# A change to a kernel

A Trainium2 kernel in raw Bass. Each change is traced through the code before it is run; then its result is given, and at the end why.

## The inputs

From the reference program:

~~~python
D_MODEL = 1024
BATCH = 1
SEQ = 128
DEPTH = 1
DEC_BATCH = 1
DEC_SEQ = 1024
PAST_LEN = 128
GRID_W = 64
H_A = 8
N_A = 64
D_A = H_A * N_A
H_B = 8
N_B = 64
D_B = H_B * N_B
LORA_W = 64
LORA_A = 64
LORA_G = 128
D_A_COLS = 3 * D_A + LORA_W + LORA_A + LORA_G
D_IN = D_A_COLS + 3 * D_B
WIN_R = 8
WIN_C = 16
N_EXPERTS = 16
EC_FACTOR = 2
D_EXPERT = 2816
RMS_EPS = 1e-6
GN_EPS = 64e-5
ATTN_SCALE = N_B ** -0.5
NEG_INF = -1e30
kernel_name = 'hybrid_rwkv7_natten_ec_diffusion_step'
_drawn_inputs = setup_inputs
def setup_inputs(seed: int = 0) -> dict:
    key = jax.random.key(seed)
    ks = jax.random.split(key, 40)
    nrm = lambda i, shape, s: jax.random.normal(ks[i], shape, jnp.float32) * s
    return {
        'x_prompt': nrm(0, (BATCH, SEQ, D_MODEL), 1.0),
        'x_sample': nrm(1, (DEC_BATCH, DEC_SEQ, D_MODEL), 1.0),
        'cache_na_k': nrm(2, (DEC_BATCH, DEPTH, PAST_LEN, H_B, N_B), 1.0),
        'cache_na_v': nrm(3, (DEC_BATCH, DEPTH, PAST_LEN, H_B, N_B), 1.0),
        'state_rwkv': nrm(4, (DEC_BATCH, DEPTH, 2, H_A, N_A, N_A), 0.5),
        'c': nrm(5, (DEC_BATCH, D_MODEL), 1.0),
        'c_ctx': nrm(6, (D_MODEL,), 1.0),
        'final_norm_g': 1.0 + nrm(7, (D_MODEL,), 0.05),
        'norm1_g': 1.0 + nrm(8, (DEPTH, D_MODEL), 0.05),
        'norm2_g': 1.0 + nrm(9, (DEPTH, D_MODEL), 0.05),
        'w_mod': nrm(10, (DEPTH, D_MODEL, 6 * D_MODEL), D_MODEL ** -0.5),
        'b_mod': nrm(11, (DEPTH, 6 * D_MODEL), 0.01),
        'w_in': nrm(12, (DEPTH, D_MODEL, D_IN), D_MODEL ** -0.5),
        'mu_prev': jax.random.uniform(ks[13], (DEPTH, D_A_COLS), jnp.float32, 0.0, 0.5),
        'mu_next': jax.random.uniform(ks[14], (DEPTH, D_A_COLS), jnp.float32, 0.0, 0.5),
        'w0': nrm(15, (DEPTH, 2, D_A), 0.5),
        'w_up': nrm(16, (DEPTH, 2, LORA_W, D_A), LORA_W ** -0.5),
        'a0': nrm(17, (DEPTH, 2, D_A), 0.5),
        'a_up': nrm(18, (DEPTH, 2, LORA_A, D_A), LORA_A ** -0.5),
        'g_up': nrm(19, (DEPTH, LORA_G, D_A), LORA_G ** -0.5),
        'k_k': 0.85 + nrm(20, (DEPTH, D_A), 0.05),
        'k_a': 1.0 + nrm(21, (DEPTH, D_A), 0.05),
        'r_k': nrm(22, (DEPTH, H_A, N_A), 0.1),
        'gn_g': 1.0 + nrm(23, (DEPTH, D_A), 0.05),
        'gn_b': nrm(24, (DEPTH, D_A), 0.01),
        'rpb': nrm(25, (DEPTH, H_B, 2 * WIN_R - 1, 2 * WIN_C - 1), 0.1),
        'w_out': nrm(26, (DEPTH, D_MODEL, D_MODEL), D_MODEL ** -0.5),
        'router': nrm(27, (DEPTH, D_MODEL, N_EXPERTS), D_MODEL ** -0.5),
        'e_gate': nrm(28, (DEPTH, N_EXPERTS, D_MODEL, D_EXPERT), D_MODEL ** -0.5),
        'e_up': nrm(29, (DEPTH, N_EXPERTS, D_MODEL, D_EXPERT), D_MODEL ** -0.5),
        'e_down': nrm(30, (DEPTH, N_EXPERTS, D_EXPERT, D_MODEL), D_EXPERT ** -0.5),
    }
def setup_inputs(seed=0):
    import zlib
    import numpy as np
    out = dict(_drawn_inputs(seed))
    spreads = {}
    factors = {'state_rwkv': 6.437, 'b_mod': 2.846, 'gn_g': 2.879, 'gn_b': 23.551, 'rpb': 3.77}
    for name, (base, spread) in spreads.items():
        noise = np.random.default_rng([zlib.crc32(name.encode()), seed]).standard_normal(out[name].shape)
        drawn = base * np.exp(spread * noise) if base else spread * noise
        out[name] = __import__('jax').numpy.asarray(drawn.astype(out[name].dtype))
    for name, factor in factors.items():
        out[name] = (out[name] * factor).astype(out[name].dtype)
    return out
~~~

## The kernel

This version passes the check below. Parts that the changes do not touch are left out, as marked.

~~~python
from contextlib import ExitStack
import concourse.bass as bass
from concourse import mybir
F32 = mybir.dt.float32
BF16 = mybir.dt.bfloat16
I32 = mybir.dt.int32
U32 = mybir.dt.uint32
ALU = mybir.AluOpType
ACT = mybir.ActivationFunctionType
AX = mybir.AxisListType
P = 128
D = 1024
KD = D // P
NS = 1024
NP = 128
NT = NS + NP
TILES = NT // P
CH = 64
CHUNKS = NT // CH
HEADS = 8
HN = 64
DA = HEADS * HN
PAIRS = HEADS // 2
# ... lines 24 to 38 left out
DECAY = 0.6065306597126334
# ... lines 40 to 42 left out
SH1, SC1, GT1, SH2, SC2, GT2 = range(6)
AHEAD = 4
RAW_WIDTH, SAMPLE, PROMPT = NT + 3, 1, NS + 2
# ... lines 46 to 51 left out
        self.bank = [ctx.enter_context(nc.psum_tensor(f"bank{i}", [P, 512], F32)) for i in range(8)]
    def sb(self, name, shape, dt=F32, ctx=None):
        return (ctx or self.ctx).enter_context(self.nc.sbuf_tensor(name, shape, dt))
    def sem(self, name):
        self.sems.append(self.nc.alloc_semaphore(name))
        return self.sems[-1]
# ... lines 58 to 66 left out
    def __init__(self, eng, sem, chip=None):
        self.eng, self.sem, self.base, self.count, self.chip = eng, sem, 0, 0, chip
# ... lines 69 to 82 left out
    return bass.AP(tensor=ap.tensor, offset=row * P, ap=[[P, n], [1, P]])
def head(K, A):
# ... lines 85 to 91 left out
    with ctx:
        def sb(name, shape, dt=F32):
            return K.sb("h_" + name, shape, dt, ctx=ctx)
        def sem(name):
            return K.sem("h_" + name)
# ... lines 97 to 107 left out
        xt = [sb(f"x{i}", [P, D]) for i in range(TILES)]
# ... lines 109 to 111 left out
        bank = K.bank
        rows_in, bias_in, bias_0 = sem("rows_in"), sem("bias_in"), sem("bias_zeroed")
        w_in = [sem(f"w_in{i}") for i in range(WB)]
        x_in = [sem(f"x_in{i}") for i in range(TILES)]
# ... lines 116 to 120 left out
        sq_ok, ms_ok, rt_ok, rc_ok, xn_ok = (sem(n) for n in ("sumsq", "meansq", "root", "recip", "xn_ok"))
# ... lines 122 to 127 left out
        with nc.Block() as block:
            @block.sync
            def _(sp):
# ... lines 131 to 137 left out
                for i in range(TILES):
                    src = A["x_sample"][0, i * P:(i + 1) * P, :] if i < 8 else A["x_prompt"][0, :, :]
                    sp.dma_start(xt[i][:, :], src).then_inc(x_in[i], 16)
# ... lines 141 to 147 left out
                for i in range(2):
                    c = (BLK + i) * P
                    sp.dma_start(K.wblk[i][:, :, :], w_in_v[:, :, c:c + P]).then_inc(wl_in[i], 16)
# ... lines 151 to 156 left out
                sp.dma_start(K.wblk[0][:, :, :], w_in_v[:, :, DA:DA + P]).then_inc(wk_in, 16)
                slabs(GROUPS * KD - 2, GROUPS * KD)
                for g in range(GROUPS):
                    sp.wait_ge(mod_ok, g + 1)
                    for j in range(CT):
                        part, k = 2 * g + j // 2, 4 * (j % 2)
# ... lines 163 to 196 left out
            def _(act):
                for name, row, n, src in (
# ... lines 199 to 203 left out
                    act.dma_start(vrows[row:row + n, :], rows_view(A[name], n, src)).then_inc(rows_in, 16)
                act.wait_ge(vec_ok, 1)
                nc.scalar.activation(sig[:, :], K.vecT[:, V_C:V_C + 16], ACT.Sigmoid).then_inc(sig_ok, 1)
                def squares(i):
                    act.wait_ge(x_in[i], 16)
                    nc.scalar.activation(junk[i % 2][:, :], xt[i][:, :], ACT.Square,
                                         accum_out=ss[:, 0, i:i + 1]).then_inc(sq_ok, 1)
# ... lines 211 to 221 left out
                act.wait_ge(a_ok, TILES)
                for k in range(4, 8):
                    for s, at, n in ((0, 0, NS), (1, NS, NP)):
                        last = nc.scalar.activation(K.hT[:, k, at:at + n], K.hT[:, k, at:at + n], ACT.Identity,
                                                    scale=K.s1[:, k, s:s + 1], bias=K.modT[:, SH1 * 8 + k, s:s + 1])
# ... lines 227 to 236 left out
            def _(dve):
# ... lines 238 to 246 left out
                def normalise(i):
                    dve.wait_ge(sq_ok, i + 1)
                    V.tensor_scalar(ss[:, 2, i:i + 1], ss[:, 0, i:i + 1], 1.0 / D, EPS, ALU.mult,
                                    ALU.add).then_inc(ms_ok, 1)
# ... lines 251 to 255 left out
                    V.tensor_scalar(xn[i % 2][:, :], xt[i][:, :], ss[:, 3, i:i + 1], None, ALU.mult).then_inc(xn_ok, 1)
                def biased(g):
                    dve.wait_ge(mm_ok, g + 1)
                    V.tensor_tensor(mod[:, g, :], bank[6 + g % 2][:, :], bias[:, g, :], ALU.add).then_inc(mod_ok, 1)
# ... lines 260 to 275 left out
                dve.wait_ge(d_ok, TILES)
# ... lines 277 to 314 left out
            def _(pe):
                pe.wait_ge(rows_in, 16 * 14)
# ... lines 317 to 360 left out
def rwkv(K, A):
# ... lines 362 to 369 left out
    with ctx:
        def sb(name, shape, dt=F32):
            return K.sb("r_" + name, shape, dt, ctx=ctx)
        HD, TABW = HEADS * (2 * WR - 1), P
        wblk = K.wblk
# ... lines 375 to 398 left out
        Z, U, S, SK, ST = (sb(n, [P, 2, HN]) for n in ("Z", "U", "S", "SK", "ST"))
        HS = [slice(h * HN, (h + 1) * HN) for h in range(2)]
        bank = K.bank
        def sem(name):
            return K.sem("r_" + name)
# ... lines 404 to 411 left out
        sq_ok, norm_ps, nroot_ok, nrs_ok = (sem(n) for n in ("ksq_ok", "norm_psum", "norm_root", "norm_recip"))
# ... lines 413 to 442 left out
        with nc.Block() as block:
            @block.sync
            def _(sp):
# ... lines 446 to 455 left out
                def receptance_weights(p):
                    sp.dma_start(wblk[1][:, :, :], w_in_v[:, :, p * P:(p + 1) * P]).then_inc(w_in[1], 16)
# ... lines 458 to 464 left out
                sp.dma_start(bass.AP(tensor=K.dram["spread"].tensor, offset=0,
                                     ap=[[TABW, HD], [HD * TABW, GRID], [1, TABW]]),
                             prow[:, :].unsqueeze(1).broadcast_to([HD, GRID, TABW])).then_inc(spread_ok, 16)
                for p in range(PAIRS):
# ... lines 469 to 472 left out
                    sp.dma_start(wblk[0][:, :, :], w_in_v[:, :, p * P + 2 * DA:p * P + 2 * DA + P]).then_inc(w_in[0], 16)
# ... lines 474 to 480 left out
                    else:
                        for i in range(2):
                            c = ACOLS + (2 - i) * DA
                            sp.dma_start(wblk[i][:, :, :], w_in_v[:, :, c:c + P]).then_inc(w_in[i], 16)
# ... lines 485 to 490 left out
                sp.wait_ge(w_in[0], 16 * (2 * PAIRS))
                sp.wait_ge(w_in[1], 16 * (PAIRS + 1))
            @block.tensor
            def _(pe):
# ... lines 495 to 545 left out
                for p in range(PAIRS):
# ... lines 547 to 568 left out
                    pe.wait_ge(sq_ok, p + 1)
# ... lines 570 to 777 left out
                pe.wait_ge(w_in[0], 16 * (2 * PAIRS))
# ... lines 779 to 785 left out
            def _(act):
                def copy_raw(first):
                    for c, (at, m) in enumerate(PIECES):
                        dst = at + SAMPLE if at < NS else PROMPT
# ... lines 790 to 802 left out
                def finish(p):
# ... lines 804 to 806 left out
                    nc.scalar.activation(rs[0:96, :], bank[0][0:96, 0:THIRD], ACT.Sqrt, bias=K.eps[0:96, 2:3],
                                         scale=1.0 / HN).then_inc(root_ok, 1)
                for p in range(PAIRS):
                    pv, pc = pv2[p % 2], pc2[p % 2]
                    def block_piece(i, c):
# ... lines 812 to 817 left out
                        dst = at + SAMPLE if at < NS else PROMPT
# ... lines 819 to 821 left out
                    def decays(d):
# ... lines 823 to 827 left out
                        nc.scalar.activation(e12[:, d, :], mid[:, d, 1, :], ACT.Exp,
                                             scale=-DECAY).then_inc(exps_ok, 1)
# ... lines 830 to 847 left out
                    nc.scalar.activation(kk[:, :], k[:, :], ACT.Square, scale=pv[:, 10:11]).then_inc(sq_ok, 1)
# ... lines 849 to 879 left out
                    def state_U(j):
                        act.wait_ge(ups, p * STEPS + j + 1)
                        nc.scalar.activation(U[:, :, :].rearrange("p d n -> p (d n)"), bank[6][:, P:2 * P], ACT.Copy,
                                             scale=-1.0).then_inc(u_ok, 1)
# ... lines 884 to 891 left out
                    def PV_KV(g):
# ... lines 893 to 895 left out
                        for d in range(2):
                            for i in range(2):
                                c, n = chunk_of(d, 2 * g + i), 2 * d + i
                                last = nc.scalar.activation(KV[g % 2][:, d, i, :],
                                                            bank[1][:, 256 + n * HN:256 + (n + 1) * HN], ACT.Copy,
                                                            scale=e12[:, d, c:c + 1])
# ... lines 902 to 921 left out
            def _(pool):
                pool.memset(prow[:, :], 0.0).then_inc(prow_ok, 1)
                for p in range(PAIRS):
# ... lines 925 to 931 left out
                    nc.gpsimd.tensor_tensor(kds[:, :], kds[:, :], aa[:, :], ALU.add).then_inc(kds_ok, 1)
            @block.vector
            def _(dve):
# ... lines 935 to 950 left out
                def constants(p):
# ... lines 952 to 956 left out
                    V.tensor_scalar(pc[:, 3:4], pv[:, 11:12], -1.0, 1.0, ALU.mult, ALU.add).then_inc(pv_ok, 1)
# ... lines 958 to 965 left out
                def finish(p):
# ... lines 967 to 970 left out
                    V.tensor_tensor(t0[:, :], t0[:, :], t1[:, :], ALU.add).then_inc(y_sum, 1)
# ... lines 972 to 997 left out
                    V.tensor_tensor(K.yA[:, p, :], kk[:, :], kds[:, :], ALU.add).then_inc(pair_ok, 1)
# ... lines 999 to 1003 left out
                def cumulated(p, d):
# ... lines 1005 to 1018 left out
                    if d:
                        V.tensor_tensor(t0[:, :], t1[:, :], sig[:, :], ALU.add).then_inc(exps_in, 1)
# ... lines 1021 to 1025 left out
                for p in range(PAIRS):
# ... lines 1027 to 1070 left out
                    def masked(g, d):
                        dve.wait_ge(mm, p * (2 * GR) + 2 * g + d + 1)
                        V.tensor_tensor(M[g % 3][:, d, :, :, :].rearrange("p i q t -> p (i q) t"),
                                        bank[d][:, :].rearrange("p (n t) -> p n t", t=P),
                                        K.causal[:, d, :, :].rearrange("p q t -> p (q t)").unsqueeze(1)
                                        .broadcast_to([P, 4, P]), ALU.mult).then_inc(m_ok, 1)
# ... lines 1077 to 1093 left out
                    def added(g, lev):
                        for d in range(2):
# ... lines 1096 to 1101 left out
                            V.tensor_tensor(TW[g % 2][:, d, a:2, :, :].rearrange("p a i t -> p (a i t)"),
                                            TW[g % 2][:, d, a:2, :, :].rearrange("p a i t -> p (a i t)"),
                                            bank[4 + d][:, a * P:2 * P], ALU.add).then_inc(tw_ok, 1)
                    def state_Z(j):
# ... lines 1106 to 1109 left out
                        V.tensor_tensor(Z[:, :, :], bank[6][:, 0:P].rearrange("p (d n) -> p d n", n=HN),
                                        PV[g % 2][:, :, i, :], ALU.add).then_inc(z_ok, 1)
                    def state_ahead(j):
# ... lines 1113 to 1116 left out
                        for d in range(2):
                            c = chunk_of(d, j)
                            last = V.scalar_tensor_tensor(SK[:, d, :], S[:, d, :], e12[:, d, c:c + 1],
                                                          KV[g % 2][:, d, i, :], ALU.mult, ALU.add)
                        last.then_inc(sk_ok, 1)
                    def state_S(j):
# ... lines 1123 to 1130 left out
                        for d in range(2):
                            c = chunk_of(d, j)
                            last = V.scalar_tensor_tensor(S[:, d, :], bank[6][:, 2 * P + d * HN:2 * P + (d + 1) * HN],
                                                          e12[:, d, c:c + 1], SK[:, d, :], ALU.mult, ALU.add)
                        last.then_inc(s_ok, 1)
                    eye = K.idc[:, :].unsqueeze(1).broadcast_to([P, 2, CH])
# ... lines 1137 to 1181 left out
def attention(K, A):
# ... lines 1183 to 1194 left out
    NU = len(units)
    ALL = PAIRS * NU
    TURNS = (0, 1, 2, 5)
    HS = [slice(h * HN, (h + 1) * HN) for h in range(2)]
    with ctx:
        def sb(name, shape, dt=F32):
            return K.sb("t_" + name, shape, dt, ctx=ctx)
        def sem(name):
            return K.sem("t_" + name)
        wblk = K.wblk + [sb("wq", [P, KD, P])]
        q, k = ([sb(f"{n}{i}", [P, NT]) for i in range(2)] for n in "qk")
        v = sb("v", [P, NT])
        vtok = [sb(f"vtok{i}", [P, TILES, P]) for i in range(2)]
# ... lines 1208 to 1216 left out
        st = sb("stats", [P, 3, 2 * NU])
        bank = K.bank
# ... lines 1219 to 1221 left out
        proj, t_ps, t_ok = sem("proj"), sem("tok_psum"), sem("tok_ok")
        q_ok, k_ok, v_ok = sem("q_ok"), sem("k_ok"), sem("v_ok")
        kv_st = sem("kv_stored")
        g_chain = sem("pool_chain")
        s_ps, s_ok, m_ok, e_ok = sem("score_psum"), sem("score_ok"), sem("max_ok"), sem("exp_ok")
# ... lines 1227 to 1232 stand in the diff
            return bank[(3, 4, 5, 0, 1, 2, 3, 4, 5)[n]] if p == 0 else bank[7]
        def turn_bank(p, u):
            return bank[6] if p == 0 and u in (1, 5) else bank[7]
        def count(p, per, i):
            return p * per + i
        with nc.Block() as block:
            @block.sync
            def _(sp):
                def weights(p, b):
                    c = ACOLS + (2, 1, 0)[b] * DA + p * P
                    sp.dma_start(wblk[b][:, :, :], w_in_v[:, :, c:c + P]).then_inc(w_in[b], 16)
# ... lines 1244 to 1249 left out
                def tables(p):
                    sv = bass.AP(tensor=K.dram["spread"].tensor, offset=GRID - 1,
# ... lines 1252 to 1257 left out
                def stores(p):
                    sp.wait_ge(t_ok, count(p, 4, 4))
                    sp.dma_start(A["new_v"].rearrange("a b t h n -> (a b t) (h n)")[:, p * P:(p + 1) * P],
                                 vtok[p % 2][:, TILES - 1, :]).then_inc(kv_st, 16)
# ... lines 1262 to 1267 left out
                for p in range(1, PAIRS):
                    for b in range(3):
                        sp.wait_ge(proj, count(p - 1, 9, 3 * b + 3))
# ... lines 1271 to 1277 left out
                        sp.wait_ge(o_ok, NU * (p - 1))
                    tables(p)
                    cache_values(p)
                    if p == 1:
                        wv = A["w_out"].rearrange("l (k p) n -> p (l k) n", p=P)
# ... lines 1283 to 1288 stand in the diff
            def _(pool):
                link = Link(pool, g_chain)
                for p in range(PAIRS):
                    tb, t9 = tab[p % 2], tab9[p % 2]
                    pool.wait_ge(tab_in[p % 2], 64 * (p // 2 + 1))
# ... lines 1294 to 1313 left out
            def _(pe):
                def piece(p, n, chunks):
# ... lines 1316 to 1329 left out
                    for kc in chunks:
                        last = nc.tensor.matmul(piece_bank(p, n)[:, 0:m], wblk[b][:, kc, :], K.hT[:, kc, at:at + m],
                                                start=(kc == 0), stop=(kc == KD - 1))
                    if chunks[-1] == KD - 1:
                        last.then_inc(proj, 1)
                def out_half(u, chunks):
                    i, j = divmod(u - 1, 2)
                    if chunks[0] == 0:
                        if u == 1:
                            pe.wait_ge(wo_in, 32)
                            pe.wait_ge(t_ok, 4 * PAIRS)
                            pe.wait_ge(q_ok, 3 * PAIRS)
                        else:
                            pe.wait_ge(half_ok, u - 1)
                        if j == 0:
                            pe.wait_ge(o_ok, (PAIRS - 1) * NU + i + 1)
                    for kc in chunks:
                        y = K.yA[:, kc, i * P:(i + 1) * P] if kc < PAIRS else K.yB[:, kc - PAIRS, i * P:(i + 1) * P]
# ... lines 1348 to 1351 left out
                def token_major(p, u):
# ... lines 1353 to 1362 left out
                    for i, t in enumerate(range(4 * u, min(4 * u + 4, TILES))):
# ... lines 1364 to 1432 left out
                pe.sem_inc(proj, 3)
# ... lines 1434 to 1462 left out
            def _(act):
                def keys(p, c):
                    at, m = PIECES[c]
                    act.wait_ge(proj, count(p, 9, 4 + c))
                    nc.scalar.activation(k[p % 2][:, at:at + m], piece_bank(p, 3 + c)[:, 0:m], ACT.Copy).then_inc(k_ok, 1)
                def token_major(p, u):
                    act.wait_ge(t_ps, count(p, 4, TURNS.index(u) + 1))
                    src = turn_bank(p, u)
# ... lines 1471 to 1473 left out
                    elif u == 2:
                        nc.scalar.activation(vtok[p % 2][:, TILES - 1, :], src[:, 0:P], ACT.Copy)
                        nc.scalar.activation(ck[p % 2][:, :], src[:, P:2 * P], ACT.Copy).then_inc(t_ok, 1)
                    else:
                        if p:
                            act.wait_ge(kv_st, 32 * p)
                        nc.scalar.activation(kout[:, :], src[:, 0:P], ACT.Copy).then_inc(t_ok, 1)
# ... lines 1481 to 1483 left out
                def exponentials(U, h):
# ... lines 1485 to 1488 left out
                    nc.scalar.activation(pr[U % 2][h][:, 0:n], s[h][:, 0:n], ACT.Exp, bias=st[:, 0, i:i + 1],
                                         accum_out=st[:, 1, i:i + 1]).then_inc(e_ok, 1)
# ... lines 1491 to 1495 left out
                def normalised(U, h):
                    i, n = 2 * (U % NU) + h, width(U)
                    act.wait_ge(r_ok, 2 * U + h + 1)
                    nc.scalar.activation(pr[U % 2][h][:, 0:n], pr[U % 2][h][:, 0:n], ACT.Copy,
                                         scale=st[:, 2, i:i + 1]).then_inc(n_ok, 1)
# ... lines 1501 to 1512 left out
                for U in range(ALL):
                    p, u = divmod(U, NU)
                    turned(U, 0)
                    if U + 1 < ALL:
                        exponentials(U + 1, 0)
                    turned(U, 1)
                    if U + 1 < ALL:
                        exponentials(U + 1, 1)
                        normalised(U + 1, 0)
                    if p + 1 < PAIRS and 3 <= u < 6:
                        keys(p + 1, u - 3)
                    heads_out(U)
                    if U + 1 < ALL:
                        normalised(U + 1, 1)
                    if p + 1 < PAIRS and u in TURNS:
                        token_major(p + 1, u)
                    if p + 1 == PAIRS and u:
                        i, j = divmod(u - 1, 2)
                        act.wait_ge(half_ps, u)
                        nc.scalar.activation(K.x2[:, i, j * 512:(j + 1) * 512], bank[7][:, :], ACT.Copy)\
                          .then_inc(half_ok, 1)
            @block.vector
            def _(dve):
                V = nc.vector
                def values(p, c):
                    at, m = PIECES[c]
                    dve.wait_ge(proj, count(p, 9, 1 + c))
                    V.tensor_copy(v[:, at:at + m], piece_bank(p, c)[:, 0:m]).then_inc(v_ok, 1)
                def queries(p, c):
                    at, m = PIECES[c]
                    dve.wait_ge(proj, count(p, 9, 7 + c))
                    V.tensor_scalar(q[p % 2][:, at:at + m], piece_bank(p, 6 + c)[:, 0:m], SCALE, None, ALU.mult)\
                     .then_inc(q_ok, 1)
                def biased(U, h):
# ... lines 1547 to 1557 left out
                    else:
# ... lines 1559 to 1563 left out
                        V.tensor_tensor(out[:, P:P + 512], a[:, :], t[:, 0:512], ALU.add)
                        if nrows > WR:
                            V.tensor_tensor(out[:, P + 512:n], b[:, P:P + GRID], t[:, 512:576], ALU.add)
                        V.tensor_copy(out[:, 0:P], b[:, 0:P]).then_inc(s_ok, 1)
                    dve.wait_ge(s_ok, G + 1)
                    V.tensor_reduce(st[:, 0, i:i + 1], out[:, 0:n], AX.X, ALU.max, negate=True).then_inc(m_ok, 1)
# ... lines 1570 to 1578 left out
                def reciprocal(U, h):
                    i = 2 * (U % NU) + h
                    dve.wait_ge(e_ok, 2 * U + h + 1)
                    V.reciprocal(st[:, 2, i:i + 1], st[:, 1, i:i + 1]).then_inc(r_ok, 1)
# ... lines 1583 to 1590 left out
                for U in range(ALL):
                    p, u = divmod(U, NU)
                    if U + 1 < ALL:
                        biased(U + 1, 0)
                    turned(U, 0)
                    if U + 1 < ALL:
                        biased(U + 1, 1)
                    turned(U, 1)
                    if U + 1 < ALL:
                        reciprocal(U + 1, 0)
                    if p + 1 < PAIRS and u < 3:
                        values(p + 1, u)
                    elif p + 1 < PAIRS and u >= 6:
# ... lines 1604 to 1609 stand in the diff
    nc = K.nc
    ctx = ExitStack()
    with ctx:
        def sb(name, shape, dt=F32):
            return K.sb("o_" + name, shape, dt, ctx=ctx)
        def sem(name):
# ... lines 1616 to 1624 stand in the diff
        st = sb("stats", [P, 6, TILES])
        aff = [sb(f"aff{i}", [P, NE]) for i in range(2)]
        bank = K.bank
        row_in, x_in = sem("rows_in"), [sem(f"x_in{i}") for i in range(2)]
        v_chain, x2_ok, sq_ok, ms_ok, rt_ok, h2_ok = (sem(n) for n in ("dve_chain", "x2", "sumsq", "meansq", "root", "h2"))
        o_ps, h_ps, hta_ok, htv_ok, l_ps, max_ok, exp_ok, aff_ok, at_ps, at_ok = (
            sem(n) for n in ("out_psum", "h2T_psum", "h2T_act", "h2T_dve", "logit_psum", "max", "exp", "aff", "affT_psum",
                             "affT"))
        h2_st, z_st = sem("h2_stored"), sem("x2_stored")
        x2 = K.x2
        with nc.Block() as block:
            def store(sp, i):
                sp.wait_ge(x2_ok, i + 1)
                dst = K.dram["ffn"][i * P:(i + 1) * P, :] if i < 8 else K.dram["ffnp"][:, :]
                sp.dma_start(dst, x2[:, i, :]).then_inc(z_st, 16)
                sp.wait_ge(h2_ok, i + 1)
                dst = K.dram["h2d"][i * P:(i + 1) * P, :] if i < 8 else K.dram["h2p"][:, :]
# ... lines 1642 to 1662 stand in the diff
            def _(pe):
                def product(i, j):
                    if i - 2 >= AHEAD:
                        pe.wait_ge(x2_ok, i - 1)
                    for kc in range(KD):
                        y = K.yA[:, kc, i * P:(i + 1) * P] if kc < PAIRS else K.yB[:, kc - PAIRS, i * P:(i + 1) * P]
                        last = nc.tensor.matmul(bank[2 * (i % 2) + j][:, :], y, wo[:, kc, j * 512:(j + 1) * 512],
# ... lines 1670 to 1672 left out
                def turned(i):
                    pe.wait_ge(h2_ok, i + 1)
                    if i:
                        pe.wait_ge(hta_ok, i)
                        pe.wait_ge(htv_ok, i)
                    for k in range(KD):
                        last = nc.tensor.transpose(bank[4 + k // 4][:, (k % 4) * P:(k % 4 + 1) * P],
                                                   h2[i % 2][:, k * P:(k + 1) * P], K.ident[:, :])
                    last.then_inc(h_ps, 1)
                def logits(i):
# ... lines 1683 to 1689 stand in the diff
                        last = nc.tensor.matmul(bank[6][:, 0:NE], h2T[:, k, :], router[:, k, :], start=(k == 0),
                                                stop=(k == KD - 1))
                    last.then_inc(l_ps, 1)
                def affinities(i):
                    pe.wait_ge(aff_ok, i + 1)
# ... lines 1695 to 1699 left out
                for i in range(TILES):
# ... lines 1701 to 1708 left out
                affinities(TILES - 1)
            @block.scalar
            def _(act):
                def exponentials(i):
                    act.wait_ge(max_ok, i + 1)
                    if i >= 2:
                        act.wait_ge(at_ps, i - 1)
                    nc.scalar.activation(aff[i % 2][:, :], bank[6][:, 0:NE], ACT.Exp, bias=st[:, 3, i:i + 1],
                                         accum_out=st[:, 4, i:i + 1]).then_inc(exp_ok, 1)
# ... lines 1718 to 1729 stand in the diff
                        affinities(i - 2)
# ... lines 1731 to 1736 stand in the diff
            @block.vector
# ... lines 1738 to 1758 stand in the diff
                def affinities(i):
                    dve.wait_ge(exp_ok, i + 1)
# ... lines 1761 to 1785 stand in the diff
    nc = K.nc
    ctx = ExitStack()
    with ctx:
        val = K.sb("k_val", [NE, TOK], ctx=ctx)
        idx = K.sb("k_idx", [NE, TOK], U32, ctx=ctx)
# ... lines 1791 to 1793 left out
        with nc.Block() as block:
            @block.sync
            def _(sp):
# ... lines 1797 to 1800 left out
                for dst, name in ((K.idxq, "idxq"), (K.gateq, "gateq")):
                    sp.dma_start(dst[:, :], bass.AP(tensor=K.dram[name].tensor, offset=0, ap=[[1, P], [P, 2]]),
# ... lines 1803 to 1824 left out
            def _(pe):
                pe.wait_ge(picked, 1)
                for j, src in enumerate((idxf, val)):
                    c = slice(j * NE, (j + 1) * NE)
                    nc.tensor.transpose(K.bank[0][:, c], src[:, 0:CAP], K.ident[0:NE, 0:NE])
                    last = nc.tensor.transpose(K.bank[1][0:CAPP, c], src[:, CAP:TOK], K.ident[0:NE, 0:NE])
                last.then_inc(turned, 1)
def experts(K, A):
# ... lines 1833 to 1839 left out
    with ctx:
        def sb(name, shape, dt=F32):
            return K.sb("e_" + name, shape, dt, ctx=ctx)
        def sem(name):
            return K.sem("e_" + name)
        wg = [sb(f"wg{i}", [P, KD, DUO * P]) for i in range(DEPTH)]
        wu = [sb(f"wu{i}", [P, KD, DUO * P]) for i in range(DEPTH)]
        wd = [sb(f"wd{i}", [P, DUO, D]) for i in range(DEPTH)]
        xe, xp = sb("xe", [P, D]), sb("xp", [P, D])
# ... lines 1849 to 1855 left out
        ye, yp = sb("ye", [P, D]), sb("yp", [P, D])
        gt2 = sb("gt2", [P, D])
        gt2p = sb("gt2p", [P, D])
        bank = K.bank
# ... lines 1860 to 1862 left out
        x_in, x_ps, xa_ok, xv_ok = sem("x_in"), sem("xT_psum"), sem("xT_act"), sem("xT_dve")
# ... lines 1864 to 1884 left out
        cell = lambda n: room[n // 2][:, (n % 2) * D:(n % 2 + 1) * D]
        fx = [cell(n) for n in range(TILES)]
        gf, fjunk = cell(TILES), [cell(TILES + 1), cell(TILES + 2)]
        fst = sb("final_stats", [P, 4, TILES + 1])
# ... lines 1889 to 1894 left out
        def part(e):
            return slice((e % 8) * CAPP, (e % 8 + 1) * CAPP)
        with nc.Block() as block:
            @block.sync
            def _(sp):
# ... lines 1900 to 1902 left out
                for e in range(NE):
                    for j in range(ND):
# ... lines 1905 to 1912 left out
                        if n == 1:
                            sp.dma_start(gt2[:, :], mod_row(K, GT2, 0)).then_inc(rows, 16)
                            sp.dma_start(gt2p[:, :], mod_row(K, GT2, 1)).then_inc(rows, 16)
# ... lines 1916 to 1930 left out
                sp.wait_ge(fy_st, 16 * (TILES - 1))
                sp.wait_ge(py_st, 16)
            @block.gpsimd
            def _(pool):
                def gather(e):
                    pool.indirect_dma_start(out=xe[:, :], out_offset=None, in_=K.dram["h2d"][:, :],
                                            in_offset=bass.IndirectOffsetOnAxis(ap=K.idx[:, e:e + 1], axis=0))\
                        .then_inc(x_in, 16)
# ... lines 1939 to 1942 left out
                def scatter_prompt(e):
                    if e:
                        K.hold(pool, scp, 16 * e)
                    pool.indirect_dma_start(out=K.dram["ffnp"][:, :],
                                            out_offset=bass.IndirectOffsetOnAxis(ap=K.idxp[:, e:e + 1], axis=0),
                                            in_=yp[part(e), :], in_offset=None, compute_op=ALU.add).then_inc(scp, 16)
# ... lines 1949 to 1955 left out
                for e in range(NE):
# ... lines 1957 to 1975 left out
                    pool.indirect_dma_start(out=K.dram["ffn"][:, :],
                                            out_offset=bass.IndirectOffsetOnAxis(ap=K.idx[:, e:e + 1], axis=0),
                                            in_=ye[:, :], in_offset=None, compute_op=ALU.add).then_inc(sc, 16)
# ... lines 1979 to 1986 left out
            def _(pe):
                def token(e, k):
                    if k == 0:
                        pe.wait_ge(x_in, 16 * e + 16)
# ... lines 1991 to 2090 left out
            def _(act):
# ... lines 2092 to 2108 left out
                def square(x, i):
                    if i > 1:
                        act.wait_ge(fsq_ok, min(i, 8) - 1)
                    return nc.scalar.activation(fjunk[i % 2], x, ACT.Square, accum_out=fst[:, 0, i:i + 1])
# ... lines 2113 to 2115 left out
                for e in range(NE):
                    for b in range(2, FB):
# ... lines 2118 to 2120 left out
                        if e == LASTE:
                            for i in SQUARES.get(b, ()):
# ... lines 2123 to 2125 left out
                                square(fx[i], i).then_inc(fsq_ok, 1)
# ... lines 2127 to 2134 left out
                for x, i, in_ok, sq, ms, rt in ((xe[:, :], 9, z_ok, zsq_ok, zms_ok, zrt_ok),
# ... lines 2136 to 2138 left out
                    square(x, i).then_inc(sq, 1)
# ... lines 2140 to 2142 left out
            def _(dve):
                V = nc.vector
                def tokens(e):
# ... lines 2146 to 2148 left out
                    V.tensor_copy(xT[e % 2][:, :, CAP:TOK], xpT[:, :, part(e)]).then_inc(xv_ok, 1)
# ... lines 2150 to 2165 left out
                def collect(e):
# ... lines 2167 to 2170 left out
                    V.tensor_copy(ypT[:, :, part(e)], yT[:, :, CAP:TOK]).then_inc(yc_ok, 1)
# ... lines 2172 to 2192 left out
                def mean_square(at, sq, value, ms):
                    dve.wait_ge(sq, value)
                    V.tensor_scalar(fst[:, 1, at], fst[:, 0, at], 1.0 / D, EPS, ALU.mult, ALU.add).then_inc(ms, 1)
# ... lines 2196 to 2199 left out
                def normed(x, i):
                    return V.scalar_tensor_tensor(x, x, fst[:, 3, i:i + 1], gf, ALU.mult, ALU.mult)
# ... lines 2202 to 2212 left out
                for e in range(NE):
                    for b in range(2, FB):
# ... lines 2215 to 2228 left out
                        if e == LASTE:
# ... lines 2230 to 2234 left out
                            for i in SCALES.get(b, ()):
                                normed(fx[i], i).then_inc(fy_ok, 1)
# ... lines 2237 to 2245 left out
                V.tensor_tensor(xe[:, :], xe[:, :], ye[:, :], ALU.add).then_inc(z_ok, 1)
# ... lines 2247 to 2251 left out
                normed(xe[:, :], 9).then_inc(zy_ok, 1)
                dve.wait_ge(f8_in, 16)
                for h in range(2):
                    n = slice(h * 512, (h + 1) * 512)
                    dve.wait_ge(pick_ps, h + 1)
                    last = V.tensor_tensor(fx[8][:, n], fx[8][:, n], bank[h][:, :], ALU.add)
# ... lines 2258 to 2261 left out
                normed(fx[8], 8).then_inc(py_ok, 1)
def trunk(nc, A):
    ctx = ExitStack()
    with ctx:
        K = Chip(nc, ctx)
        for name, shape in (("mod_rows", (96, P)), ("spread", (GRID, HEADS * (2 * WR - 1) * P)), ("h2d", (NS, D)),
                            ("h2p", (NP, D)), ("ffn", (NS, D)), ("ffnp", (NP, D)), ("gateq", (NE, CAPP))):
            K.dram[name] = nc.dram_tensor("scratch_" + name, shape, F32, kind="Internal").ap()
        K.dram["idxq"] = nc.dram_tensor("scratch_idxq", (NE, CAPP), U32, kind="Internal").ap()
        K.ident = K.sb("ident", [P, P])
        K.eps = K.sb("eps", [P, 3])
        K.vecT = K.sb("vecT", [P, V_ROWS])
        K.modT = K.sb("modT", [P, 16, 2])
        K.s1 = K.sb("s1", [P, KD, 2])
        K.affT = K.sb("affT", [NE, NT])
        K.idx = K.sb("idx", [P, NE], U32)
        K.idxp = K.sb("idxp", [CAPP, NE], U32)
        K.gate = K.sb("gate", [P, NE])
        K.gatep = K.sb("gatep", [CAPP, NE])
        K.idxq = K.sb("idxq", [P, 2], U32)
        K.gateq = K.sb("gateq", [P, 2])
        mixed = ExitStack()
        with mixed:
            big = K.sb("hT_x2", [P, KD * NT], ctx=mixed)
            K.hT = big[:, :].rearrange("p (k t) -> p k t", k=KD)
            K.x2 = big[:, :].rearrange("p (i n) -> p i n", i=TILES)
            K.yA = K.sb("yA", [P, PAIRS, NT], ctx=mixed)
            K.wblk = [K.sb(f"wblk{i}", [P, KD, P], ctx=mixed) for i in range(2)]
            scan = ExitStack()
            with scan:
# ... lines 2292 to 2299 left out
                K.wup = [K.sb(f"wup{d}", [P, P], ctx=scan) for d in range(2)]
                K.gup = K.sb("gup", [P, P], ctx=scan)
                head(K, A)
                K.next_stage()
                rwkv(K, A)
# ... lines 2305 to 2310 stand in the diff
            K.next_stage()
        topk(K, A)
        K.next_stage()
        experts(K, A)
_INS = ["x_prompt", "x_sample", "cache_na_k", "cache_na_v", "state_rwkv", "c", "c_ctx", "final_norm_g", "norm1_g",
        "norm2_g", "w_mod", "b_mod", "w_in", "mu_prev", "mu_next", "w0", "w_up", "a0", "a_up", "g_up", "k_k", "k_a",
        "r_k", "gn_g", "gn_b", "rpb", "w_out", "router", "e_gate", "e_up", "e_down"]
_OUTS = [("y_prompt", (1, NP, D)), ("y_sample", (1, NS, D)), ("new_k", (1, 1, NP, HEADS, HN)),
         ("new_v", (1, 1, NP, HEADS, HN)), ("new_s", (1, 1, 2, HEADS, HN, HN))]
def kernel(**inputs):
# ... lines 2321 to 2324 left out
    arrays, A = {}, {}
    for name in _INS:
        a = np.ascontiguousarray(inputs[name])
        arrays["in_" + name] = a
        A[name] = nc.dram_tensor("in_" + name, a.shape, mybir.dt.from_np(a.dtype), kind="ExternalInput").ap()
    for name, shape in _OUTS:
        A[name] = nc.dram_tensor("out_" + name, shape, F32, kind="ExternalOutput").ap()
# ... lines 2332 to 2334 left out
~~~

## The check

Each version is built for the chip and then run in the instruction-level simulator with its race detector on. The run must end, and the outputs must be finite and agree with the reference within bounds. A version can fail by a data race, a semaphore race, a deadlock, NaN or inf, wrong values, a read of memory that it has not written, or a refusal by the build. The simulator fills memory that was never written with NaN and refuses most reads of bytes that still belong to an earlier tile.

## Change 1, to the kernel above

~~~diff
--- before.py
+++ after.py
@@ -1227,6 +1227,7 @@
         r_ok, n_ok, pt_ps, pta_ok, ptv_ok = (sem(n) for n in ("recip_ok", "probs_ok", "PT_psum", "PT_act", "PT_dve"))
         o_ps, o_ok, wo_in = sem("O_psum"), sem("O_ok"), sem("wo_in")
         half_ps, half_ok = sem("out_half_psum"), sem("out_half_ok")
+        row_in, g2_in, s2_ok = sem("rows_in"), sem("norm_g_in"), sem("s2_ok")
         w_in_v = A["w_in"].rearrange("l (k p) n -> p (l k) n", p=P)
         L = HD * TABW
         def piece_bank(p, n):
@@ -1283,6 +1284,13 @@
                         for j in range(2):
                             sp.dma_start(K.wo[:, 4 * j:4 * j + 4, :], wv[:, 4 * j:4 * j + 4, :]).then_inc(wo_in, 16)
                 stores(PAIRS - 1)
+                sp.wait_ge(proj, 9 * PAIRS)
+                for x in range(2):
+                    sp.dma_start(K.x01[x], A["x_sample"][0, x * P:(x + 1) * P, :]).then_inc(row_in, 16)
+                    sp.dma_start(K.gt1[x], mod_row(K, GT1, x)).then_inc(row_in, 16)
+                sp.dma_start(K.first_s2, mod_row(K, SC2, 0)).then_inc(row_in, 16)
+                sp.dma_start(K.first_sh2, mod_row(K, SH2, 0)).then_inc(row_in, 16)
+                sp.dma_start(K.g2, bass.AP(tensor=A["norm2_g"].tensor, offset=0, ap=[[0, P], [1, D]])).then_inc(row_in, 16)
                 sp.wait_ge(kv_st, 32 * PAIRS)
                 sp.wait_ge(wo_in, 32)
             @block.gpsimd
@@ -1604,6 +1612,9 @@
                         queries(p + 1, u - 6)
                     if U + 1 < ALL:
                         reciprocal(U + 1, 1)
+                    if U == ALL - 2:
+                        dve.wait_ge(row_in, 16 * 7)
+                        V.scalar_tensor_tensor(K.first_s2, K.first_s2, 1.0, K.g2, ALU.add, ALU.mult)
 def mod_row(K, part, s, n=P):
     return bass.AP(tensor=K.dram["mod_rows"].tensor, offset=(2 * KD * part + s) * P, ap=[[0, n], [2 * P, KD], [1, P]])
 def output(K, A):
@@ -1616,9 +1627,10 @@
             return K.sem("o_" + name)
         wo = K.wo
         router = sb("router", [P, KD, NE])
-        gt1, s2, sh2 = (sb(n, [P, 2, D]) for n in ("gt1", "s2", "sh2"))
-        g2 = sb("g2", [P, D])
+        gt1 = K.gt1
+        s2, sh2 = (sb(n, [P, 2, D]) for n in ("s2", "sh2"))
         xt = [sb(f"x{i}", [P, D]) for i in range(2)]
+        router_in = sem("router_in")
         h2 = [sb(f"h2{i}", [P, D]) for i in range(2)]
         junk = sb("junk", [P, D])
         h2T = sb("h2T", [P, KD, P])
@@ -1642,21 +1654,20 @@
                 sp.dma_start(dst, h2[i % 2][:, :]).then_inc(h2_st, 16)
             @block.sync
             def _(sp):
-                for s in range(2):
-                    for part, dst in ((GT1, gt1), (SC2, s2), (SH2, sh2)):
-                        sp.dma_start(dst[:, s, :], mod_row(K, part, s)).then_inc(row_in, 16)
-                sp.dma_start(g2[:, :], bass.AP(tensor=A["norm2_g"].tensor, offset=0, ap=[[0, P], [1, D]]))\
-                  .then_inc(row_in, 16)
                 sp.dma_start(router[:, :, :], A["router"].rearrange("l (k p) e -> p (l k) e", p=P))\
-                  .then_inc(row_in, 16)
+                  .then_inc(router_in, 16)
+                for i in (2, 3):
+                    sp.dma_start(xt[i % 2][:, :], A["x_sample"][0, i * P:(i + 1) * P, :]).then_inc(x_in[i % 2], 16)
+                sp.dma_start(s2[:, 0, :], K.first_s2).then_inc(row_in, 16)
+                sp.dma_start(sh2[:, 0, :], K.first_sh2).then_inc(row_in, 16)
+                sp.dma_start(s2[:, 1, :], mod_row(K, SC2, 1)).then_inc(row_in, 16)
+                sp.dma_start(sh2[:, 1, :], mod_row(K, SH2, 1)).then_inc(row_in, 16)
                 for i in range(TILES):
-                    if i >= 2:
-                        sp.wait_ge(x2_ok, i - 1)
-                    src = A["x_sample"][0, i * P:(i + 1) * P, :] if i < 8 else A["x_prompt"][0, :, :]
-                    sp.dma_start(xt[i % 2][:, :], src).then_inc(x_in[i % 2], 16)
-                    if i:
-                        store(sp, i - 1)
-                store(sp, TILES - 1)
+                    if 2 <= i < TILES - 2:
+                        sp.wait_ge(x2_ok, i + 1)
+                        src = A["x_sample"][0, (i + 2) * P:(i + 3) * P, :] if i + 2 < 8 else A["x_prompt"][0, :, :]
+                        sp.dma_start(xt[i % 2][:, :], src).then_inc(x_in[i % 2], 16)
+                    store(sp, i)
                 sp.wait_ge(h2_st, 16 * TILES)
                 sp.wait_ge(z_st, 16 * TILES)
             @block.tensor
@@ -1683,7 +1694,7 @@
                     pe.wait_ge(hta_ok, i + 1)
                     pe.wait_ge(htv_ok, i + 1)
                     if i == 0:
-                        pe.wait_ge(row_in, 16 * 8)
+                        pe.wait_ge(router_in, 16)
                     else:
                         pe.wait_ge(exp_ok, i)
                     for k in range(KD):
@@ -1718,12 +1729,16 @@
                 def affinities(i):
                     act.wait_ge(at_ps, i + 1)
                     nc.scalar.activation(K.affT[:, i * P:(i + 1) * P], bank[7][0:NE, 0:P], ACT.Copy).then_inc(at_ok, 1)
-                for i in range(TILES):
+                def square(i):
                     act.wait_ge(x2_ok, i + 1)
                     nc.scalar.activation(junk[:, :], x2[:, i, :], ACT.Square, accum_out=st[:, 0, i:i + 1])\
                       .then_inc(sq_ok, 1)
+                def root(i):
                     act.wait_ge(ms_ok, i + 1)
                     nc.scalar.activation(st[:, 2, i:i + 1], st[:, 1, i:i + 1], ACT.Sqrt).then_inc(rt_ok, 1)
+                square(0)
+                root(0)
+                for i in range(TILES):
                     if i:
                         exponentials(i - 1)
                     if i >= 2:
@@ -1731,6 +1746,10 @@
                     act.wait_ge(h_ps, i + 1)
                     nc.scalar.activation(h2T[:, 0:4, :].rearrange("p a b -> p (a b)"), bank[4][:, :], ACT.Copy)\
                       .then_inc(hta_ok, 1)
+                    if i + 1 < TILES:
+                        act.wait_ge(sq_ok, i + 1)
+                        square(i + 1)
+                        root(i + 1)
                 exponentials(TILES - 1)
                 affinities(TILES - 2)
                 affinities(TILES - 1)
@@ -1738,21 +1757,19 @@
             def _(dve):
                 V = nc.vector
                 link = Link(dve, v_chain)
-                dve.wait_ge(row_in, 16 * 8)
-                link(V.tensor_scalar(s2[:, :, :], s2[:, :, :], 1.0, None, ALU.add))
-                link(V.tensor_tensor(s2[:, :, :], s2[:, :, :], g2[:, :].unsqueeze(1).broadcast_to([P, 2, D]), ALU.mult))
                 def residual(i):
                     s = 0 if i < 8 else 1
                     if i < AHEAD:
-                        last = V.tensor_tensor(x2[:, i, :], x2[:, i, :], gt1[:, s, :], ALU.mult)
+                        last = V.tensor_tensor(x2[:, i, :], x2[:, i, :], gt1[s], ALU.mult)
                     else:
                         dve.wait_ge(o_ps, i - AHEAD + 1)
                         for j in range(2):
                             c = slice(j * 512, (j + 1) * 512)
-                            last = V.tensor_tensor(x2[:, i, c], bank[2 * (i % 2) + j][:, :], gt1[:, s, c], ALU.mult)
+                            last = V.tensor_tensor(x2[:, i, c], bank[2 * (i % 2) + j][:, :], gt1[s][:, c], ALU.mult)
                     link(last)
-                    dve.wait_ge(x_in[i % 2], 16 * (i // 2 + 1))
-                    V.tensor_tensor(x2[:, i, :], x2[:, i, :], xt[i % 2][:, :], ALU.add).then_inc(x2_ok, 1)
+                    if i >= 2:
+                        dve.wait_ge(x_in[i % 2], 16 * (i // 2))
+                    V.tensor_tensor(x2[:, i, :], x2[:, i, :], K.x01[i] if i < 2 else xt[i % 2][:, :], ALU.add).then_inc(x2_ok, 1)
                 def maximum(i):
                     dve.wait_ge(l_ps, i + 1)
                     V.tensor_reduce(st[:, 3, i:i + 1], bank[6][:, 0:NE], AX.X, ALU.max, negate=True).then_inc(max_ok, 1)
@@ -1761,25 +1778,37 @@
                     link(V.reciprocal(st[:, 1, i:i + 1], st[:, 4, i:i + 1]))
                     V.tensor_scalar(aff[i % 2][:, :], aff[i % 2][:, :], st[:, 1, i:i + 1], None,
                                     ALU.mult).then_inc(aff_ok, 1)
-                for i in range(TILES):
-                    s = 0 if i < 8 else 1
-                    residual(i)
-                    if i:
-                        maximum(i - 1)
+                def mean(i):
                     dve.wait_ge(sq_ok, i + 1)
                     V.tensor_scalar(st[:, 1, i:i + 1], st[:, 0, i:i + 1], 1.0 / D, EPS, ALU.mult, ALU.add)\
                      .then_inc(ms_ok, 1)
+                def normed(i):
+                    s = 0 if i < 8 else 1
                     dve.wait_ge(rt_ok, i + 1)
                     link(V.reciprocal(st[:, 5, i:i + 1], st[:, 2, i:i + 1]))
                     if i >= 2:
                         dve.wait_ge(h2_st, 16 * (i - 1))
-                    link(V.scalar_tensor_tensor(h2[i % 2][:, :], x2[:, i, :], st[:, 5, i:i + 1], s2[:, s, :], ALU.mult,
+                    if i == 2:
+                        dve.wait_ge(row_in, 16 * 4)
+                        link(V.scalar_tensor_tensor(s2[:, 1, :], s2[:, 1, :], 1.0, K.g2, ALU.add, ALU.mult))
+                    scale, shift = (K.first_s2, K.first_sh2) if i < 3 else (s2[:, s, :], sh2[:, s, :])
+                    link(V.scalar_tensor_tensor(h2[i % 2][:, :], x2[:, i, :], st[:, 5, i:i + 1], scale, ALU.mult,
                                                 ALU.mult))
-                    V.tensor_tensor(h2[i % 2][:, :], h2[i % 2][:, :], sh2[:, s, :], ALU.add).then_inc(h2_ok, 1)
+                    V.tensor_tensor(h2[i % 2][:, :], h2[i % 2][:, :], shift, ALU.add).then_inc(h2_ok, 1)
+                residual(0)
+                mean(0)
+                for i in range(TILES):
+                    normed(i)
+                    if i:
+                        maximum(i - 1)
+                    if i + 1 < TILES:
+                        residual(i + 1)
                     if i:
                         affinities(i - 1)
                     dve.wait_ge(h_ps, i + 1)
                     V.tensor_copy(h2T[:, 4:8, :].rearrange("p a b -> p (a b)"), bank[5][:, :]).then_inc(htv_ok, 1)
+                    if i + 1 < TILES:
+                        mean(i + 1)
                 maximum(TILES - 1)
                 affinities(TILES - 1)
 def topk(K, A):
@@ -2305,6 +2334,8 @@
                 K.next_stage()
             K.yB = K.sb("yB", [P, PAIRS, NT], ctx=mixed)
             K.wo = K.sb("wo", [P, KD, D], ctx=mixed)
+            K.gt1 = [w[:, :, :].rearrange("p a b -> p (a b)") for w in K.wblk]
+            K.x01, K.first_s2, K.first_sh2, K.g2 = [K.x2[:, 4 + i, :] for i in range(2)], K.x2[:, 6, :], K.x2[:, 7, :],                 K.x2[:, 8, :]
             attention(K, A)
             K.next_stage()
             output(K, A)
~~~

### Trace

1. Hunks, in order.
   - Attention gains semaphores `row_in, g2_in, s2_ok`.
   - Attention's SP gains `wait_ge(proj, 9 * PAIRS)` and seven DMAs into `K.x01`, `K.gt1`, `K.first_s2`, `K.first_sh2`, `K.g2`.
   - Attention's DVE gains one `scalar_tensor_tensor` at `U == ALL - 2`.
   - Output drops its own `gt1` and `g2`, and adds `router_in`.
   - Output's SP reorders the `xt`, `s2`, `sh2` loads and the stores.
   - PE logits wait on `router_in`.
   - ACT splits into `square` and `root`, run one tile ahead.
   - DVE splits into `mean` and `normed`, with `residual(i + 1)` pulled ahead.
   - The trunk defines the aliases.

2. Aliases. `K.gt1` views `wblk[0]` and `wblk[1]`, each [128, 8, 128], as [128, 1024]. `K.x2` and `K.hT` both cover `big`, 9216 fp32 per partition. Slots 4 to 8 are columns 4096 to 9215. The tuple assignment has four targets and four values, the first being a list of two. Slots: x01 = 4, 5; first_s2 = 6; first_sh2 = 7; g2 = 8. Every view is made before `attention` runs, so the names exist.

3. Do the attention DMAs overwrite live `hT` or `wblk` bytes? Each piece ends in `last.then_inc(proj, 1)`, and `count(p, 9, i)` places the total at 36. `pe.sem_inc(proj, 3)` is a sequencer increment and proves nothing by itself. The other 33 come from matmuls, though, so 36 needs every one of them complete. The Trainium skill's tensor engine page says matmuls start and complete in program order. The printed readers of `hT` and `wblk` are these pieces, and the weight loads precede them. Out halves are written by ACT into `K.x2[:, i, ...]` with i = (u-1)//2, u = 1..8, so slots 0 to 3, disjoint from 4 to 8. `yA` and `yB` are separate. No conflict.

4. Can the new DVE wait hang? DMAs on `row_in`: 2 x 2 in the loop plus three = 7, so 112 = `16 * 7`. SP reaches them after `stores(PAIRS - 1)`, which waits for `t_ok` 16. The last pair's turned tiles and pieces are produced during pair 2's units (`p + 1 < PAIRS`). `U == ALL - 2` lies in pair 3, so nothing SP needs comes later than DVE's block. The wait is for the full total, which honours the page's warning about several DMAs sharing one semaphore.

5. The DVE instruction has no increment. It computes (SC2 + 1) * g2, in place over equal elements, SBUF operands with an immediate: legal. Its first readers are in the output block, across the block's end and `K.next_stage()`. Units of `ALL - 1` follow it on the same queue with increments (`turned`), and VectorE is strict FIFO. The body of `next_stage` is left out; the same boundary carries `x2` slots 0 to 3 from ACT to DVE.

6. Output operand bytes. Who overwrites `x2[4..8]`, and when?
   - `residual(0)` and `residual(1)` read slots 4 and 5. `residual(4)` and `residual(5)`, on the same engine, come at trips 3 and 4, with linked waits between.
   - Slot 6 is read by `normed(0..2)` and by the SP copy into `s2[:, 0, :]`. The copy is closed by `dve.wait_ge(row_in, 16 * 4)` at `normed(2)`, before `residual(6)` at trip 5.
   - Slot 7 is the same, with `residual(7)` at trip 6.
   - Slot 8, g2, is last read at `normed(2)`; `residual(8)` is at trip 7.
   The four DMAs on output's `row_in` are s2[0], sh2[0], s2[1], sh2[1] = 64. s2[0] copies the already scaled row; s2[1] is scaled at i = 2 and linked. For i = 3..7, s = 0; for i = 8, s = 1. Values match the old formula.

7. `xt` counts. Loads 2 and 3 come first, then at SP i = 2..6 the loads of 4..8. Slot 0 takes 2, 4, 6, 8; slot 1 takes 3, 5, 7. The wait is `16 * (i // 2)`: 16 at 2 and 3, 32 at 4 and 5, 48 at 6 and 7, 64 at 8. Each refill follows `wait_ge(x2_ok, i + 1)`, so the residual that read the slot is done, and only one load per semaphore is in flight. Source for i + 2 = 8 is `x_prompt`: right.

8. `h2` reuse. `normed(i)` waits `h2_st >= 16*(i-1)`. Stores i-2 and i-1 may both be in flight, since h2_ok = i already holds, so on silicon the count could mix. Store(i-1) was equally allowed before this wait in the old loop, gated by the same `h2_ok` value from the previous trip. The edit neither adds a store nor lowers the value, so what overlap is possible is unchanged; some risk stays with the timing. The PE side is closed by the previous trip's `h_ps` wait.

9. ACT and DVE by hand.
   - Trip 0: DVE `residual(0)`; ACT `square(0)`; DVE `mean(0)`; ACT `root(0)`; DVE `normed(0)`, `residual(1)`; PE turns tile 0; ACT copies bank 4, DVE copies bank 5, ACT `square(1)`; DVE `mean(1)`; ACT `root(1)`.
   - Trip 1: `normed(1)` has rt_ok 2; `maximum(0)` needs logits(0), which has both copies; `exponentials(0)` then releases `affinities(0)`.
   - Trip 4: `root(4)` was done at ACT trip 3, after `mean(4)`, which is after htv 4. No cycle.
   - Trip 8: no look-ahead, then the tail as before.

10. Moved reads. `normed(i)` reads `x2[i]` written by DVE: `mean(i)` waited sq_ok i+1, and ACT had waited x2_ok i+1. `h2T` overwrite: ACT's copy i follows `exponentials(i-1)`, thus max_ok i and l_ps i; DVE's copy follows `maximum(i-1)`. `junk` reuse has the added `wait_ge(sq_ok, i + 1)`. `st[:, 1, i]` is rewritten in `affinities(i)`, one trip after rt_ok i+1. Bank 6 stays guarded by `exp_ok`.

11. Does pulling `residual(i + 1)` ahead of `htv_ok` i+1 close a cycle with PE? It waits `o_ps >= i + 1 - 3` from i + 1 = 4. PE's loop lines are left out. `product` waits `x2_ok >= i - 1`, the release of the two banks of tile i-2, which fits products issued two tiles ahead. In that form product(i + 1) precedes PE's waits on htv i+1. A one-tile-ahead order placed after logits(i) would hang; no printed line shows it.

12. Router: one DMA on `router_in`, waited at 16 before logits(0). Space shrinks by 12 KiB per partition in output. Unused semaphores are harmless apart from an unseen total.

13. Forecast: no printed line yields a fault. The riskiest access is the SP copy out of `x2[:, 6, :]` and `x2[:, 7, :]`, closed by `dve.wait_ge(row_in, 16 * 4)`; the remaining doubt is PE's unseen product order. A pass is expected.

Verdict before the run: it passes the check (chance of passing: 82 in 100).

### Result

The version failed with a semaphore race.

~~~text
SemaphoreRace: DVE (I-19188) waits for semaphore $121 o_h2_stored >= 16, which can be met by SP (I-18682) (incremented it to 16) and also by SP (I-18686) (incremented it to 32): on hardware the wait may pass after either.
~~~

## Trying a fix

The message concerns `normed(2)`: DVE waits for `o_h2_stored >= 16`, meaning `store(0)`. SP I-18682 brings the count to 16 and I-18686, `store(1)`, to 32. `store(1)` needs only `h2_ok >= 2`, from `normed(1)`, so it follows neither this wait nor the completion of `store(0)`; engine increments of both can mix. Step 8 saw the mixing but called it unchanged. Formerly SP issued `xt` load 2 after `store(0)`, and `residual(2)` awaited that load before the `h2_st` wait; this likely proved `store(0)` complete. The change moves loads 2 and 3 ahead of all stores. Each later `normed(i)` has the same slip. The repair needs a count per `h2` slot: `store(i)` then follows the slot's preceding wait through `h2_ok`, and the early loads remain.

~~~diff
--- before.py
+++ after.py
@@ -1643,5 +1643,5 @@
             sem(n) for n in ("out_psum", "h2T_psum", "h2T_act", "h2T_dve", "logit_psum", "max", "exp", "aff", "affT_psum",
                              "affT"))
-        h2_st, z_st = sem("h2_stored"), sem("x2_stored")
+        h2_st, z_st = [sem(f"h2_stored{i}") for i in range(2)], sem("x2_stored")
         x2 = K.x2
         with nc.Block() as block:
@@ -1652,5 +1652,5 @@
                 sp.wait_ge(h2_ok, i + 1)
                 dst = K.dram["h2d"][i * P:(i + 1) * P, :] if i < 8 else K.dram["h2p"][:, :]
-                sp.dma_start(dst, h2[i % 2][:, :]).then_inc(h2_st, 16)
+                sp.dma_start(dst, h2[i % 2][:, :]).then_inc(h2_st[i % 2], 16)
             @block.sync
             def _(sp):
@@ -1669,5 +1669,6 @@
                         sp.dma_start(xt[i % 2][:, :], src).then_inc(x_in[i % 2], 16)
                     store(sp, i)
-                sp.wait_ge(h2_st, 16 * TILES)
+                for i in range(2):
+                    sp.wait_ge(h2_st[i], 16 * ((TILES + 1 - i) // 2))
                 sp.wait_ge(z_st, 16 * TILES)
             @block.tensor
@@ -1788,5 +1789,5 @@
                     link(V.reciprocal(st[:, 5, i:i + 1], st[:, 2, i:i + 1]))
                     if i >= 2:
-                        dve.wait_ge(h2_st, 16 * (i - 1))
+                        dve.wait_ge(h2_st[i % 2], 16 * (i // 2))
                     if i == 2:
                         dve.wait_ge(row_in, 16 * 4)
~~~

For tile i, `16 * (i // 2)` counts exactly the earlier stores of its slot, and `store(i)` cannot issue until DVE has passed that wait. The ending waits are 80 and 64, for five and four stores. One more semaphore is allocated, against an unseen total. The refills of `xt` and the four row loads keep safe counts by recount; a fault hidden behind the first, perhaps in the unseen PE order, is the remaining risk. A pass is expected. Chance of passing: 88 in 100.

The patched version passed the check.

The run confirms the repair; the patched version was not run on a chip. The patch cures the fault and gives up no overlap, only one more semaphore. Printed lines show no other place to mend. "`store(1)` needs only `h2_ok >= 2`" is loose: `store` also waits for `x2_ok >= 2`, but `residual(1)` gives that before `normed(1)` on DVE, so the conclusion stands. "`store(i)` cannot issue until DVE has passed that wait" holds for its `h2` DMA; its `x2` DMA may issue earlier.

## Why change 1 failed

The deciding rule: an increment that a wait does not count is safe when it is ordered after the wait, or after the increments that the wait counted. The Trainium skill's DMA page gives the reason, a count mixed from two DMAs in flight. Here the increment of store 1 has neither order. Before the change, the place of load 2 behind store 0, with DVE's `x_in` wait, likely meant that store 0 had landed before DVE reached the `h2_st` wait, so that store 1 could no longer meet it too early (inferred).

On a chip (not run), early engines of store 1 can fill the count while another engine still reads `h2[0]`, which `normed(2)` then overwrites. That would be harm.

The trace in hindsight. Step 8 went wrong. It saw that both stores "may both be in flight", then closed with "what overlap is possible is unchanged". It compared the store count, the waited value and the `h2_ok` gate, and treated the old loop as equally exposed.

The removed lines answered it: the old SP loop issued the load of tile i, then `store(sp, i - 1)`, and the old DVE loop ran `residual(i)` with its `x_in` wait before the `h2_st` wait. By the DMA page, a semaphore increment lands after every earlier write from that SDMA engine, and both transfers span 128 partitions, hence all 16 engines. So the old order plausibly protected a chip too (inferred, not run).

Step 7 recorded the new early loads without asking what their old place had ordered. Step 13 went wrong with step 8: "no printed line yields a fault" is false, since `store`, the new SP loop and the `h2_st` wait are all printed. It then named a copy out of `x2` as the riskiest access.

To carry over. When a change moves loads ahead of stores on a DMA queue, check whether a wait on a load's semaphore had been proving an earlier store finished. If two stores counted by one semaphore can be in flight at a wait for an intermediate value, that value identifies neither.
